# A change to a kernel

A Trainium2 kernel in raw Bass. Each change is traced through the code before it is run; then its result is given, and at the end why.

## The inputs

From the reference program:

~~~python
D_MODEL = 1024
BATCH = 1
SEQ = 256
DEPTH = 2
DN_HEADS = 4
DN_HEAD_DIM = 128
DN_WIDTH = DN_HEADS * DN_HEAD_DIM
DN_CONV = 4
DN_CHUNK = 64
SWA_HEADS = 8
SWA_HEAD_DIM = 64
SWA_WIDTH = SWA_HEADS * SWA_HEAD_DIM
DILATED_CONFIGS = ((128, 1), (512, 4), (2048, 16))
ATTN_BLOCK = 128
ROPE_THETA = 500000.0
ROPE_DIM = SWA_HEAD_DIM // 4
D_MIX = DN_WIDTH + SWA_WIDTH
IN_SPLITS = (3 * DN_WIDTH, DN_WIDTH, DN_HEADS, DN_HEADS, SWA_WIDTH, SWA_WIDTH, SWA_WIDTH)
IN_WIDTH = sum(IN_SPLITS)
D_FF = 2816
FFN_CONV = 3
NORM_EPS = 1e-6
DEPTH_2 = 1
HEAD_DIM = D_MODEL // 16
GLA_HEADS = 4
GLA_DK = HEAD_DIM // 2
GLA_DV = HEAD_DIM
GLA_GATE_RANK = 16
GLA_GATE_TAU = 16.0
GLA_CHUNK = 64
CONV_CH = 4 * HEAD_DIM
CONV_GROUPS = 4
CONV_WIDTH = 31
DIFF_HEADS = 4
DIFF_D = HEAD_DIM
Q_BLOCK = 128
D_MIX_2 = GLA_HEADS * GLA_DV + CONV_CH + DIFF_HEADS * 2 * DIFF_D
N_IN = sum(IN_SPLITS_2)
N_GROUPS = 4
EXPERTS_PER_GROUP = 4
N_EXPERTS = N_GROUPS * EXPERTS_PER_GROUP
TOP_K = 2
def setup_inputs(seed=0):
    out = dict(first_inputs(seed))
    for name, value in second_inputs(seed + 1).items():
        if name != "x":
            out[name + "_2"] = value
    return out
def setup_inputs(seed=0):
    import zlib
    import numpy as np
    out = dict(_drawn_inputs(seed))
    spreads = {}
    factors = {'post_ffn_norm': 2.752,
     'mix_norm_g_2': 5.645,
     'gla_gate_b_2': 8.0,
     'gla_norm_g_2': 42.7,
     'conv_b_2': 29.059,
     'conv_norm_g_2': 200.0,
     'conv_norm_b_2': 200.0,
     'diff_qnorm_g_2': 8.0,
     'diff_knorm_g_2': 8.0,
     'diff_lq2_2': 8.0,
     'diff_lk2_2': 8.0,
     'diff_subln_g_2': 153.756,
     'ffn_norm_g_2': 16.119,
     'router_group_b_2': 109.532,
     'router_expert_b_2': 135.128}
    for name, (base, spread) in spreads.items():
        noise = np.random.default_rng([zlib.crc32(name.encode()), seed]).standard_normal(out[name].shape)
        drawn = base * np.exp(spread * noise) if base else spread * noise
        out[name] = __import__('jax').numpy.asarray(drawn.astype(out[name].dtype))
    for name, factor in factors.items():
        out[name] = (out[name] * factor).astype(out[name].dtype)
    return out
~~~

## The kernel

This version passes the check below. Parts that the changes do not touch are left out, as marked.

~~~python
from contextlib import ExitStack
import concourse.bass as bass
import numpy as np
from concourse import mybir
ALU = mybir.AluOpType
ACT = mybir.ActivationFunctionType
AX_X = mybir.AxisListType.X
F32 = mybir.dt.float32
F32R = mybir.dt.float32r
P = 128
S = 256
NT = S // P
D = 1024
KD = D // P
DEPTH = 2
# ... lines 16 to 18 left out
FF = 2816
NP_FF = FF // P
# ... lines 21 to 26 left out
GB = 16
# ... lines 28 to 35 left out
SLOTS = 3
T_Z, T_BQ, T_BV, T_WOUT, T_UP = 12, 16, 24, 28, 36
DOWN_LAG = 2
LAYER_TILES = T_UP + 3 * NP_FF
T2 = DEPTH * LAYER_TILES
# ... lines 41 to 49 left out
assert RING % SLOTS == 0 and LAYER_TILES % RING == 0 and DENSE_TILES % RING == 0 and T_UP % RING == 0
# ... lines 51 to 86 left out
GLU_LOOPS = (NP_FF - PEEL) // PAIRS
assert (NP_FF - PEEL) % PAIRS == 0 and SLOTS == 3
CREDITS = PAIRS
HALF = D // 2
MIX_ORDER = (4, 5, 6, 7, 0, 1, 2, 3)
LAYER_SUMS = (2, 4)
# ... lines 93 to 109 left out
    at, out = 0, {}
# ... lines 111 to 119 left out
A_COLS, A_W = columns(
    ("pre", KD), ("conv", 12 * CONV), ("onorm", 1), ("alog", 1), ("dt", 1), ("wba", KD * 64))
F_COLS, F_W = columns(("pre", KD), ("conv", NP_FF * 2 * FCONV), ("bias", NP_FF * 2))
# ... lines 123 to 130 left out
        self.engine, self.sem, self.start, self.n = engine, sem, start, 0
# ... lines 132 to 140 left out
        self.sem, self.start = sem, start
# ... lines 142 to 145 left out
        self.region, self.width, self.at = region, width, 0
# ... lines 147 to 154 left out
def block_program(nc, xt, wtiles, etiles, consts, packa, packf, packb, packp, out):
    v, a, pl, t = nc.vector, nc.scalar, nc.gpsimd, nc.tensor
    ctx = ExitStack()
    with ctx:
# ... lines 159 to 169 left out
        def sem(name):
            return ctx.enter_context(nc.semaphore(name))
        x = sb("x", NT, D)
# ... lines 173 to 175 left out
        ring = sb("ring", SLOTS, 1024)
# ... lines 177 to 179 left out
        w_both, w_hi, w_lo = split("w", SLOTS, 1024)
# ... lines 181 to 193 left out
        sizes = {"region": ARENA, "h": D * NT, "y": D * NT}
# ... lines 195 to 205 left out
        post_mix, post_ffn = region[:, 0:D], region[:, 2 * D:3 * D]
# ... lines 207 to 251 left out
        assert ar.at >= 3 * D
# ... lines 253 to 281 left out
        ar.at = SORTED
# ... lines 283 to 323 left out
        at = 0
# ... lines 325 to 332 left out
        y_parts = [over("y_parts0", "y", 0, 2, D), over("y_parts1", "h", 0, 2, D)]
# ... lines 334 to 337 left out
        def raw_slot(n):
            i = raw_place(n)
            if i < SLOTS:
                return ring[:, i, :]
# ... lines 342 to 351 left out
        def token_sums(banks, c):
            return psum[:, banks[c]:banks[c] + 2, :].rearrange("p b d -> p (b d)")
# ... lines 354 to 365 left out
        def turned(banks, k, part=slice(0, S)):
            at = k % (KD // 2) // 2 * S
            return bank[banks[k // (KD // 2)] + k % 2][:, at + part.start:at + part.stop]
        def cc(name, i=0, w=None, rows_=slice(0, P)):
# ... lines 370 to 372 left out
        def pa_(name, i=0, w=1, rows_=slice(0, P)):
            return pa[rows_, A_COLS[name][0] + i:A_COLS[name][0] + i + w]
        def pf_(name, i=0):
            return pf[:, bass.ds(F_COLS[name][0] + i, 1)]
        def pb_(name, i=0, w=1, rows_=slice(0, P)):
            return pb[rows_, B_COLS[name][0] + i:B_COLS[name][0] + i + w]
        ident, ones, bd64, eps = cc("ident"), cc("ones256")[:, 0:P], cc("bd64"), cc("eps")
        x_in, consts_in, masks_in, packb_in = [sem(f"x_in{c}") for c in range(NT)], sem("consts_in"), sem("masks_in"), sem("packb_in")
        packa_in, packf_in = sem("packa_in"), sem("packf_in")
        w_in = [sem(f"w_in{i}") for i in range(SLOTS)]
        hi_ready, lo_ready = sem("hi_ready"), sem("lo_ready")
        tile_done = sem("tile_done")
        dve_chain, pool_chain = sem("dve_chain"), sem("pool_chain")
        pre_sq, pre_part, pre_std, pre_inv, pre_scaled, pre_turned = (
            sem(f"pre_{n}") for n in ("sq", "part", "std", "inv", "scaled", "turned"))
        sums_done, post_sq, post_part, post_std, post_in = (
# ... lines 389 to 394 stand in the diff
        silu_ready = sem("silu_ready")
        sqk_ready = sem("sqk_ready")
        proj_evac = sem("proj_evac")
        ba_done = sem("ba_done")
        sp_act, sp_dve = sem("sp_act"), sem("sp_dve")
        beta_ready = sem("beta_ready")
        decay_ready = sem("decay_ready")
        rows_ready = sem("rows_ready")
        l2_sum, l2_std, l2_inv, l2_row, qk_ready = (sem(n) for n in ("l2_sum", "l2_std", "l2_inv", "l2_row", "qk_ready"))
        rope_rot, rope_used, rope_cos, rope_done = (
            sem(f"rope_{n}") for n in ("rot", "used", "cos", "done"))
        cols_done, cols_ready = sem("cols_done"), sem("cols_ready")
        bc_done, bc_act, bc_dve = sem("bc_done"), sem("bc_act"), sem("bc_dve")
        gam_ready, gb_ready, kbg_ready = sem("gam_ready"), sem("gb_ready"), sem("kbg_ready")
        gram_done, gram_used = sem("gram_done"), sem("gram_used")
# ... lines 410 to 426 left out
        dsq_ready, dn_sum, dn_std, dn_inv, dn_row, dn_ready = (sem(f"dn_{n}") for n in ("sq", "sum", "std", "inv", "row", "ready"))
# ... lines 428 to 430 left out
        pr_sub, pr_pos, pr_exp, pr_q, pr_ready = (sem(f"pr_{n}") for n in ("sub", "pos", "exp", "q", "ready"))
# ... lines 432 to 437 left out
        cm_done, cc_ready, csq_ready, cn_ready, conv_mix = (
            sem(f"conv_{n}") for n in ("mean", "centred", "sq", "norm", "mix"))
# ... lines 440 to 470 left out
        ex_lo = Again(tr_dve, DEPTH * 4)
        pt_done = Again(tr_done, DEPTH * 4)
        pt_ready = Again(gb_ready, DEPTH * 4)
        y_done = Again(att_pv, DEPTH * 8)
        y_hi = Again(rec_act, DEPTH * 7)
        y_lo = Again(att_pn, DEPTH * 8)
        sc_done = Again(rec_pe, DEPTH * 6)
        ex_add = Again(qk_ready, DEPTH * 4)
        e_in = [Again(w_in[i], DENSE_TILES // SLOTS * 16) for i in range(SLOTS)]
        e_in += [Again(x_in[c], 16) for c in range(NT)]
        e_in += [Again(sem(f"e_in{i}"), 0) for i in range(FEW_RAWS, RAWS)]
        out_done = sem("out_done")
        def second_tensor(pe, tile_in, product, wblock, project, project_two, project_tokens, token_product, lengths, spread, turn, keep_warm, transpose, scores):
            halves = bd64.rearrange("p (a b) -> p a b", b=64)[:, :, 0]
            pe.wait_ge(packb_in, 16)
# ... lines 486 to 492 stand in the diff
                            pe.wait_ge(cz_ready, CONV_VALUES.index(u - 4) + 1)
                        else:
                            pe.wait_ge(u_evac, evacuated(u - 4))
                    project(n, n % SLOTS, bank[u % 4][:, 0:S])
                elif u in U_TOKENS:
                    pair, half = divmod(U_TOKENS.index(u), 2)
                    if half == 0:
                        pe.wait_ge(u_evac, evacuated((U_DVA - 3, U_DVA - 1, U_DVA + 1)[pair]))
                    project_tokens(n, n % SLOTS, half, [bank[pair % 2 * 2 + c] for c in range(NT)])
                elif u in U_TAPS:
                    if u == U_TAPS[0]:
                        pe.wait_ge(cz_low, 2)
                        pe.wait_ge(st_copied, 2)
                    tile_in(n)
                    for i in range(KD):
# ... lines 508 to 521 left out
                if u == 3:
# ... lines 523 to 525 left out
                    t.matmul(bank[5][:, S:2 * S], pb_("gatew", 0, P, slice(0, GRANK)), g_lr[0:GRANK, :],
# ... lines 527 to 621 left out
            def out_part(i, both=range(NT)):
                k, n = MIX_ORDER_2[i], T2 + U_WOUT + i
                if 0 in both:
                    tile_in(n)
# ... lines 626 to 679 left out
            def gather(out_, k, first, end):
                for c in range(NT):
                    for part in range(2):
                        mm = t.matmul(out_, x_parts[:, part, c, k * P:(k + 1) * P], pm[:, c, first:end],
                                      start=c == 0 and part == 0, stop=c == NT - 1 and part == 1)
# ... lines 685 to 716 left out
            def expert_down(i, between=None):
# ... lines 718 to 724 left out
                for jj in range(DOWNS):
                    w_ = weights_in(E_AT[(p, e, UPS + jj)])
                    for n, b in enumerate(blocks_of(p)):
                        still = hid_both[:, :, hidden_place(i, n), jj * P:(jj + 1) * P]
                        for j in range(2):
                            mm = product(acc_bank(p, n, j), still, w_[:, :, j * HALF:(j + 1) * HALF],
# ... lines 731 to 744 left out
            def scatter(p, j, first, last):
                for c in range(NT):
                    for n, b in enumerate(blocks_of(p)):
                        for part in range(2):
                            mm = t.matmul(bank[TOKEN_SUMS + 2 * c + j], pmt[:, b, c * P:(c + 1) * P],
                                          y_parts[y_place(p, n)][:, part, j * HALF:(j + 1) * HALF],
                                          start=first and n == 0 and part == 0,
                                          stop=last and part == 1)
# ... lines 753 to 784 left out
        def second_scalar(act, pre_root, pre_hi, softplus, refill_hi):
            def refill(u):
                refill_hi(T2 // SLOTS, u)
# ... lines 788 to 796 left out
            def pair_decay(g):
                part = g_pr[:, 4 * g:4 * g + 4, :].rearrange("p r (b j) -> p r b j", j=GB)[:, :, :, 0:4 * g + 4]
                act.wait_ge(pr_sub, g + 1)
                a.activation(part, part, ACT.Relu).then_inc(pr_pos, 1)
                act.wait_ge(pr_pos, g + 1)
                a.activation(part, part, ACT.Exp, scale=-1.0).then_inc(pr_exp, 1)
# ... lines 803 to 813 left out
            for u in range(U_STEPS):
# ... lines 815 to 833 left out
                if u in AT:
                    refill(AT[u])
# ... lines 836 to 903 left out
            refill(U_WOUT)
# ... lines 905 to 910 left out
            refill(U_WOUT + 1)
            act.wait_ge(hn_sum, 3)
            a.activation(c_rms[:], bank[1][:, 0:8], ACT.Sqrt, bias=eps, scale=1.0 / 64).then_inc(hn_std, 1)
            refill(U_WOUT + 2)
            refill(U_WOUT + 3)
# ... lines 916 to 922 left out
            refill(U_WOUT + 4)
# ... lines 924 to 939 left out
            a.activation(r_std[:], r_len[:], ACT.Sqrt, bias=eps, scale=1.0 / D).then_inc(rt_std.sem, 1)
# ... lines 941 to 967 left out
            def result_hi(p):
                for n in range(len(blocks_of(p))):
                    for j in range(2):
                        expert_sums_in(act, p, n, j)
                        a.activation(y_parts[y_place(p, n)][:, 0, j * HALF:(j + 1) * HALF], acc_bank(p, n, j),
# ... lines 973 to 996 left out
        def second_vector(dve, pre_scale, pre_lo, softplus, refill_lo, part_lo):
            def refill(u):
                refill_lo(T2 // SLOTS, u)
# ... lines 1000 to 1004 left out
            v.tensor_tensor(thin_w_lo[:, 0:KD * GRANK], pb_("wglr", 0, KD * GRANK), thin_w_hi[:, 0:KD * GRANK].bitcast(F32),
                            ALU.subtract).then_inc(thin_lo, 1)
# ... lines 1007 to 1015 left out
            def parted(j):
                dve.wait_ge(cz_parted, j + 1)
                v.tensor_tensor(cz_lo[:, j, :], c_z[:, j, :], cz_hi[:, j, :].bitcast(F32), ALU.subtract).then_inc(cz_low, 1)
# ... lines 1019 to 1043 left out
            def query_decays():
                by_block = g_c[:].rearrange("p (b r) -> p b r", r=GB)
                dve.wait_ge(gc_ready, 1)
                v.tensor_tensor(g_qe[:, GB:].rearrange("p (b r) -> p b r", r=GB),
                                by_block[:, 0:NGB - 1, GB - 1].unsqueeze(2).to_broadcast([P, NGB - 1, GB]),
                                by_block[:, 1:NGB, :], ALU.subtract).then_inc(qe_ready, 1)
            def between_blocks(g):
                lo, hi = BETWEEN[g]
                dve.wait_ge(ge_ready, (2, 4, 5)[g])
                keys = slice(0, (hi - 1) * GB)
# ... lines 1054 to 1065 left out
            def by_key(row, g):
                part = row[:].rearrange("p (b j) -> p b j", j=GB)[:, :, 0:4 * g + 4]
                return part.unsqueeze(1).to_broadcast([P, 4, NGB, 4 * g + 4])
            def by_query(row, g):
                part = row[:].rearrange("p (b r) -> p r b", r=GB)[:, 4 * g:4 * g + 4, :]
                return part.unsqueeze(3).to_broadcast([P, 4, NGB, 4 * g + 4])
            def pairs_b(g):
# ... lines 1073 to 1075 left out
                v.tensor_tensor(pair_part(g), by_key(g_b, g), by_query(g_b, g), ALU.subtract).then_inc(pr_sub, 1)
# ... lines 1077 to 1114 left out
            def difference(j):
# ... lines 1116 to 1119 left out
                parts = (slice(0, P), slice(P, 3 * P))
                for c, part in enumerate(parts):
                    ch.mark(v.tensor_scalar(d_prob[:, 2 * j, part], d_prob[:, 2 * j, part],
                                            d_rz[:, 4 * j + c:4 * j + c + 1], None, ALU.mult))
                ch.dep()
                for c, part in enumerate(parts):
                    ins = v.scalar_tensor_tensor(d_prob[:, 2 * j, part], d_prob[:, 2 * j + 1, part],
                                                 d_rz[:, 4 * j + 2 + c:4 * j + 3 + c], d_prob[:, 2 * j, part],
                                                 ALU.mult, ALU.add)
                ins.then_inc(df_pn, 1)
            for u in range(U_STEPS):
# ... lines 1131 to 1134 left out
                if u == U_CONV + 4:
                    log_decays()
                    dve.wait_ge(lam_exp, 1)
                    ch.mark(v.scalar_tensor_tensor(nlam, lam_e[:, 1:2], -LAMBDA_INIT, lam_e[:, 0:1], ALU.add, ALU.subtract))
# ... lines 1139 to 1143 left out
                if u in AT:
                    refill(AT[u])
# ... lines 1146 to 1191 left out
            refill(U_WOUT)
# ... lines 1193 to 1212 left out
            refill(U_WOUT + 1)
            dve.wait_ge(hn_std, 3)
            v.reciprocal(c_inv, c_rms).then_inc(hn_inv, 1)
            refill(U_WOUT + 2)
            refill(U_WOUT + 3)
# ... lines 1218 to 1222 left out
            refill(U_WOUT + 4)
# ... lines 1224 to 1227 left out
            for c in range(NT):
                for j in range(2):
                    part = slice(j * HALF, (j + 1) * HALF)
                    sums_in(dve, 2 * DEPTH, c, j, T2 + U_EXP)
                    v.tensor_tensor(x[:, c, part], x[:, c, part], bank[SECOND_SUMS[c] + j], ALU.add).then_inc(x_half.sem, 1)
# ... lines 1233 to 1236 left out
            def parted_lo(c):
                dve.wait_ge(*xs_hi(c + 1))
                v.tensor_tensor(x_parts[:, 1, c, :], x[:, c, :], x_parts[:, 0, c, :].bitcast(F32), ALU.subtract).then_inc(xs_lo.sem, 1)
# ... lines 1240 to 1290 left out
            v.tensor_tensor(r_e[:], r_log[:, :, 0:NG], b4(r_max), ALU.subtract).then_inc(r_sub.sem, 1)
            def gathered_lo(out_, src, hi, k):
                dve.wait_ge(*ga_hi(k + 1))
                v.scalar_tensor_tensor(out_, src, pb_("ffn", k % KD), hi.bitcast(F32), ALU.mult, ALU.subtract).then_inc(ga_lo.sem, 1)
            def weight_lo(n):
                dve.wait_ge(*e_hi(n + 1))
                w_ = weight_slot(n)
                v.tensor_tensor(w_[:, 1], raw_slot(n), w_[:, 0].bitcast(F32), ALU.subtract).then_inc(e_lo.sem, 1)
# ... lines 1299 to 1302 left out
            def local_scores():
# ... lines 1304 to 1315 left out
                v.tensor_tensor(r_d, r_l2, r_l1, ALU.subtract).then_inc(r_sub.sem, 1)
# ... lines 1317 to 1344 left out
            def hidden_lo(i):
                p, e = STEPS[i]
                for n in range(len(blocks_of(p))):
                    at_ = hidden_place(i, n)
                    dve.wait_ge(*ex_hi(hidden_count(i - 1) + n + 1))
                    v.tensor_tensor(hid_lo[:, at_, :], bank[2 + n if p == 0 else 1][:, 0:S], hid_hi[:, at_, :].bitcast(F32),
                                    ALU.subtract).then_inc(ex_lo.sem, 1)
            def result_lo(p):
                for n in range(len(blocks_of(p))):
                    for j in range(2):
                        dve.wait_ge(*y_hi(finished(p - 1) + 2 * n + j + 1))
                        y_ = y_parts[y_place(p, n)][:, :, j * HALF:(j + 1) * HALF]
                        v.tensor_tensor(y_[:, 1], acc_bank(p, n, j), y_[:, 0].bitcast(F32), ALU.subtract).then_inc(y_lo.sem, 1)
# ... lines 1358 to 1379 left out
            for j in range(2):
                for c in range(NT):
                    part = slice(j * HALF, (j + 1) * HALF)
                    dve.wait_ge(*sc_done(2 * j + c + 1))
                    v.tensor_tensor(x[:, c, part], x[:, c, part], bank[TOKEN_SUMS + 2 * c + j], ALU.add).then_inc(ex_add.sem, 1)
# ... lines 1385 to 1390 left out
        def _(sp):
# ... lines 1392 to 1394 left out
            for s in range(SLOTS):
                sp.dma_start(ring[:, s, :], wtiles[s]).then_inc(w_in[s], 16)
            sp.dma_start(cst[:, C_FIRST:], consts[:, C_FIRST:]).then_inc(masks_in, 16)
            sp.dma_start(pb[:], packb).then_inc(packb_in, 16)
            for n in range(SLOTS, RING):
                sp.wait_ge(lo_ready, n - SLOTS + 1)
                sp.dma_start(ring[:, n % SLOTS, :], wtiles[n]).then_inc(w_in[n % SLOTS], 16)
            with sp.Fori(1, DENSE_TILES // RING) as r:
                for s in range(RING):
                    sp.wait_ge(lo_ready, r * RING + s - SLOTS + 1)
                    sp.dma_start(ring[:, s % SLOTS, :], wtiles[bass.ds(r * RING + s, 1)].rearrange("o p n -> (o p) n")
# ... lines 1406 to 1417 left out
            for j in range(2):
                for c in range(NT):
                    part = slice(j * HALF, (j + 1) * HALF)
                    sp.wait_ge(*ex_add(2 * j + c + 1))
                    sp.dma_start(out[:, c, part], x[:, c, part]).then_inc(out_done, 16)
            sp.wait_ge(out_done, 64)
        @block.tensor
        def _(pe):
            def tile_in(n):
                pe.wait_ge(lo_ready, n + 1)
            def product(out_, still, moving, first, last):
                t.matmul(out_, still[:, 0], moving[:, 0], start=first, stop=False)
                t.matmul(out_, still[:, 0], moving[:, 1], start=False, stop=False)
                return t.matmul(out_, still[:, 1], moving[:, 0], start=False, stop=last)
            def wblock(s, k):
                return w_both[:, :, s, k * P:(k + 1) * P]
            def token_product(banks, still, s, first, last, halves=range(NT)):
                for c in halves:
                    for j in range(2):
                        mm = product(bank[banks[c] + j], still[:, :, c * P:(c + 1) * P],
                                     w_both[:, :, s, j * HALF:(j + 1) * HALF], first, last)
                        if last and 2 * c + j < 2 * NT - 1:
                            mm.then_inc(sums_done, 1)
                if NT - 1 in halves:
                    mm.then_inc(tile_done, 1)
            def project(n, s, out_):
                tile_in(n)
# ... lines 1445 to 1454 stand in the diff
                                     k == 0, k == KD - 1)
                        if k == KD - 1:
                            mm.then_inc(tile_done, 1)
            def project_tokens(n, s, half, banks):
                tile_in(n)
                for c in range(NT):
                    here = slice(c * P, (c + 1) * P)
                    for i in range(KD // 2):
                        k, both = half * (KD // 2) + i, slice(i * S, (i + 1) * S)
                        mm = product(banks[c][:, 0:S], act_both[:, :, k, here], w_both[:, :, s, both], k == 0, k == KD - 1)
                mm.then_inc(tile_done, 1)
            def lengths(out_, x_part, select, first=True, last=True):
                n = select.shape[1]
                for c in range(NT):
                    mm = t.matmul(out_[:, c * n:(c + 1) * n], x_part[:, c * P:(c + 1) * P], select,
# ... lines 1470 to 1481 left out
            def turn(i, banks):
                for c in range(NT):
                    for g in range(2):
                        pe.wait_ge(pre_scaled, (i * NT + c) * 2 + g + 1)
                        for odd in range(2):
                            for k in range(g * KD // 2 + odd, (g + 1) * KD // 2, 2):
                                mm = transpose(turned(banks, k, slice(c * P, (c + 1) * P)), scaled[:, c, k * P:(k + 1) * P])
# ... lines 1489 to 1491 left out
                        keep_warm(2)
            def transpose(out_, in_):
                return t.transpose(out_, in_, ident)
            def scores(i, q, k, b):
                lo, j = 64 * (i % 2), i // 2
                t.matmul(b[:, 0:P], q[lo:lo + 64, j, 0:P], k[lo:lo + 64, j, 0:P], start=True, stop=True)
                return t.matmul(b[:, P:3 * P], q[lo:lo + 64, j, P:S], k[lo:lo + 64, j, :], start=True, stop=True)
            pe.wait_ge(consts_in, 16)
            keep_warm(24)
            turn(0, LAYER_SUMS)
            def layer(l):
                pe.wait_ge(packa_in, l * 16 + 16)
                for n in range(T_WOUT):
                    if 4 <= n < T_Z + 4:
                        pe.wait_ge(conv_ready, l * 12 + n - 3)
# ... lines 1507 to 1513 stand in the diff
                        project(l * LAYER_TILES + n, n % SLOTS, bank[n % 4][:, 0:S])
                    else:
                        project_tokens(l * LAYER_TILES + n, n % SLOTS, n % 2, [bank[n // 2 * 2 % 4 + c] for c in range(NT)])
                    if n == T_Z - 1:
                        pe.wait_ge(thin_lo, l + 1)
                        for k in range(KD):
                            mm = product(bank[4][0:64, S:2 * S], thin_both[:, :, k * 64:(k + 1) * 64], act_both[:, :, k, :],
                                         k == 0, k == KD - 1)
                        mm.then_inc(ba_done, 1)
                    if T_Z <= n < T_BQ:
                        for i in range(2 * (n - T_Z), 2 * (n - T_Z) + 2):
                            pe.wait_ge(sqk_ready, l * 8 + i + 1)
                            mm = lengths(bank[6][:, 2 * i:2 * i + 2], sqk[:, i, :], ones[:, 0:1])
                        if n == T_BQ - 1:
                            mm.then_inc(l2_sum, 1)
# ... lines 1529 to 1666 left out
                def out_part(i, halves=range(NT)):
                    k, n = MIX_ORDER[i], T_WOUT + i
                    if 0 in halves:
                        tile_in(l * LAYER_TILES + n)
                        pe.wait_ge(mix_lo, l * KD + i + 1)
                    token_product(LAYER_SUMS, act_both[:, :, k, :], n % SLOTS, i == 0, i == KD - 1, halves)
# ... lines 1673 to 1683 left out
                for c in range(NT):
                    for i in range(KD - SLOTS, KD):
                        out_part(i, (c,))
                keep_warm(14)
                turn(2 * l + 1, LAYER_SUMS)
                def step(r, k, p, q, up=True, down=True, start=False, stop=False, halves=range(NT)):
                    if up:
                        pe.wait_ge(ffn_free, l * NP_FF + p + 1)
                        for w in range(2):
                            project(r * SLOTS + (k + w), (k + w) % SLOTS, bank[UP_BANKS[2 * q + w]][:, 0:S])
                        k = k + 2
                    if down:
                        if 0 in halves:
                            tile_in(r * SLOTS + k)
                            pe.wait_ge(hid_done, l * NP_FF + p + 1)
# ... lines 1699 to 1705 stand in the diff
                    step(r0 + (p - 1), 1, p, p % PAIRS, start=p == DOWN_LAG)
                with pe.Fori(0, GLU_LOOPS) as i:
                    for q in range(PAIRS):
                        step(r0 + i * PAIRS + (q + PEEL - 1), 1, i * PAIRS + (q + PEEL), q)
                for c in range(NT):
                    for p in range(NP_FF, NP_FF + DOWN_LAG):
                        step(r0 + (NP_FF - 1), 1 + p - NP_FF, p, p % PAIRS, up=False, stop=p == NP_FF + DOWN_LAG - 1, halves=(c,))
                keep_warm(14)
                turn(2 * l + 2, LAYER_SUMS)
            for l in range(DEPTH):
                layer(l)
            second_tensor(pe, tile_in, product, wblock, project, project_two, project_tokens, token_product, lengths, spread, turn, keep_warm, transpose, scores)
        @block.scalar
        def _(act):
            def make_hi(n, s, loads):
                act.wait_ge(w_in[s], loads * 16)
                a.activation(w_hi[:, s, :], ring[:, s, :], ACT.Copy).then_inc(hi_ready, 1)
# ... lines 1723 to 1725 left out
            def pre_root(i, c):
                for j in range(2):
                    at, part = 2 * c + j, slice(j * HALF, (j + 1) * HALF)
                    if i:
                        act.wait_ge(x_ready, (i - 1) * 4 + at + 1)
                    a.activation(gained[:, c, part], x[:, c, part], ACT.Square, accum_out=x_sum[:, at:at + 1]).then_inc(pre_sq, 1)
                    act.wait_ge(pre_sq, i * 4 + at + 1)
                    if j == 0:
                        a.activation(x_part[:, c:c + 1], x_sum[:, at:at + 1], ACT.Identity, bias=eps,
                                     scale=1.0 / D).then_inc(pre_part, 1)
                    else:
                        act.wait_ge(pre_part, i * NT + c + 1)
                        a.activation(x_rms[:, c:c + 1], x_sum[:, at:at + 1], ACT.Sqrt, bias=x_part[:, c:c + 1],
                                     scale=1.0 / D).then_inc(pre_std, 1)
            def pre_hi(at, gain, banks):
                for k in range(KD):
# ... lines 1742 to 1744 left out
                    else:
                        act.wait_ge(h_lo, at + k - 1)
                    a.activation(act_hi[:, k, :], turned(banks, k), ACT.Copy, scale=gain(k)).then_inc(h_hi, 1)
            def post_root(r, last, between=None):
                for c in range(NT):
                    if c == 1 and between:
                        between()
                    for j in range(2):
                        sums_in(act, r, c, j, last)
                        at = 2 * c + j
                        a.activation(scaled[:, c, j * HALF:(j + 1) * HALF], bank[LAYER_SUMS[c] + j], ACT.Square,
                                     accum_out=y_sum[:, at:at + 1]).then_inc(post_sq, 1)
                        act.wait_ge(post_sq, r * 4 + at + 1)
                        if j == 0:
                            a.activation(y_part[:, c:c + 1], y_sum[:, at:at + 1], ACT.Identity, bias=eps,
                                         scale=1.0 / D).then_inc(post_part, 1)
                        else:
                            act.wait_ge(post_part, r * NT + c + 1)
                            a.activation(y_rms[:, c:c + 1], y_sum[:, at:at + 1], ACT.Sqrt, bias=y_part[:, c:c + 1],
                                         scale=1.0 / D).then_inc(post_std, 1)
# ... lines 1765 to 1781 left out
            pre_hi(0, lambda k: pa_("pre", k), LAYER_SUMS)
            make_hi(2, 2, 1)
            def layer(l):
                def refill(n):
                    refill_hi(l * (LAYER_TILES // SLOTS), n)
# ... lines 1787 to 1792 left out
                for n in range(T_Z):
                    act.wait_ge(tile_done, l * LAYER_TILES + n + 1)
                    a.activation(qkvc[:, n, :], bank[n % 4][:, 0:S], ACT.Copy,
                                 scale=pa_("conv", n * CONV + CONV - 1)).then_inc(conv_first, 1)
                    refill(n)
                    if n == 0:
                        a.activation(thin_w_hi, pa_("wba", 0, KD * 64), ACT.Copy).then_inc(thin_hi, 1)
                    if n >= 1:
                        silu(n - 1)
                for n in range(T_Z, T_WOUT):
                    act.wait_ge(tile_done, l * LAYER_TILES + n + 1)
# ... lines 1804 to 1814 left out
                    if n == T_Z:
                        silu(T_Z - 1)
                        act.wait_ge(ba_done, l + 1)
                        softplus(0, l, bank[4][32:36, S:2 * S], pa_("dt", rows_=slice(32, 36)), 1.0, spt, 32, 36)
                    refill(n)
                    if n == T_Z:
                        a.activation(cols[32:36, 1, 0:1], pa_("alog", rows_=slice(32, 36)), ACT.Exp).then_inc(decay_ready, 1)
# ... lines 1822 to 1889 left out
                refill(T_WOUT)
# ... lines 1891 to 1893 left out
                for k in range(1, KD - SLOTS):
                    refill(T_WOUT + k)
                post_root(2 * l, l * LAYER_TILES + T_UP, lambda: refill(T_UP - 3))
# ... lines 1897 to 1899 left out
                refill(T_UP - 2)
                pre_hi(l * 16 + 8, lambda k: pf_("pre", k), LAYER_SUMS)
                refill(T_UP - 1)
                def step(r, k, p, q, up=True, down=True, late=False):
                    if up:
                        act.wait_ge(gelu_done, l * NP_FF + p + 1)
                        act.wait_ge(hid_done, l * NP_FF + p + 1)
                        for w, dst in enumerate((glu_g, glu_v)):
                            act.wait_ge(tile_done, r * SLOTS + (k + w + 1))
                            a.activation(dst[:, q, :], bank[UP_BANKS[2 * q + w]][:, 0:S], ACT.Identity,
                                         scale=pf_("conv", p * 6 + w * 3 + 2), bias=pf_("bias", p * 2 + w)).then_inc(glu_first, 1)
                            refill_hi(r, k + w)
                        act.wait_ge(glu_ready, l * NP_FF + p + 1)
                        a.activation(glu_a[:, q, :], glu_g[:, q, :], ACT.Gelu_apprx_tanh).then_inc(gelu_done, 1)
                        k = k + 2
                    if down and not late:
                        refill_hi(r, k)
                    if up:
                        act.wait_ge(prod_done, l * NP_FF + p + 1)
                        a.activation(last_hi if late else hid_hi[:, q, :], glu_p[:, q, :], ACT.Copy).then_inc(hi_done, 1)
                    if late:
                        refill_hi(r, k)
                r0 = l * (LAYER_TILES // SLOTS) + T_UP // SLOTS
                for p in range(DOWN_LAG):
                    step(r0, 2 * p, p, p % PAIRS, down=False)
                for p in range(DOWN_LAG, PEEL):
                    step(r0 + (p - 1), 1, p, p % PAIRS)
                with act.Fori(0, GLU_LOOPS - 1) as i:
                    for q in range(PAIRS):
                        step(r0 + i * PAIRS + (q + PEEL - 1), 1, i * PAIRS + (q + PEEL), q)
                for p in range(NP_FF - PAIRS, NP_FF):
                    step(r0 + (p - 1), 1, p, p % PAIRS, late=p == NP_FF - 1)
                a.activation(credit[:, 19:20], eps, ACT.Sqrt)
                post_root(2 * l + 1, (l + 1) * LAYER_TILES)
                act.wait_ge(packa_in, l * 16 + 32)
                for c in range(NT):
                    pre_root(2 * l + 2, c)
                refill_hi(r0 + (NP_FF - 1), 1)
                pre_hi(l * 16 + 16, lambda k: pa_("pre", k), LAYER_SUMS)
                refill_hi(r0 + (NP_FF - 1), DOWN_LAG)
            for l in range(DEPTH):
                layer(l)
# ... lines 1942 to 1952 stand in the diff
            def pre_scale(i, c):
                dve.wait_ge(pre_std, i * NT + c + 1)
                v.reciprocal(x_inv[:, c:c + 1], x_rms[:, c:c + 1]).then_inc(pre_inv, 1)
                dve.wait_ge(pre_inv, i * NT + c + 1)
# ... lines 1957 to 1964 stand in the diff
            def result_gain(ch, r, c, post):
                for j in range(2):
                    part = slice(j * HALF, (j + 1) * HALF)
                    dve.wait_ge(post_sq, r * 4 + 2 * c + j + 1)
                    ch.mark(v.tensor_tensor(gained[:, c, part], bank[LAYER_SUMS[c] + j], post[:, part], ALU.mult))
            def result_add(ch, r, c):
                dve.wait_ge(post_std, r * NT + c + 1)
                ch.mark(v.reciprocal(y_inv[:, c:c + 1], y_rms[:, c:c + 1]))
                ch.dep()
                for j in range(2):
                    part = slice(j * HALF, (j + 1) * HALF)
                    v.scalar_tensor_tensor(x[:, c, part], gained[:, c, part], y_inv[:, c:c + 1], x[:, c, part],
                                           ALU.mult, ALU.add).then_inc(x_ready, 1)
            def residual(ch, r, i, post, between=None):
                for c in range(NT):
# ... lines 1980 to 1985 left out
            def softplus(step, ch, l, sp, lo, hi):
# ... lines 1987 to 1993 left out
                else:
                    dve.wait_ge(sp_dve, l * 2 + 2)
                    ch.mark(v.scalar_tensor_tensor(ab, u, -1.0, e, ALU.add, ALU.subtract))
# ... lines 1997 to 2003 left out
                    ch.mark(v.tensor_tensor(r, r, ab, ALU.subtract))
# ... lines 2005 to 2009 left out
            for n in range(2):
                make_lo(n, n)
            dve.wait_ge(packa_in, 16)
            pre_lo(0, lambda k: pa_("pre", k), LAYER_SUMS)
            make_lo(2, 2)
            def layer(l):
                ch = Chain(dve, dve_chain, l * DVE_LINKS)
                def refill(n):
                    refill_lo(l * (LAYER_TILES // SLOTS), n)
                for n in range(T_Z):
                    src, dst = bank[n % 4], qkvc[:, n, :]
                    dve.wait_ge(conv_first, l * 12 + n + 1)
                    for j in range(1, CONV):
                        if j > 1:
                            ch.dep()
                        ins = v.scalar_tensor_tensor(dst[:, j:], src[:, 0:S - j], pa_("conv", n * CONV + CONV - 1 - j),
# ... lines 2026 to 2029 left out
                    refill(n)
                    if n == 1:
                        dve.wait_ge(thin_hi, l + 1)
                        v.tensor_tensor(thin_w_lo, pa_("wba", 0, KD * 64), thin_w_hi.bitcast(F32), ALU.subtract).then_inc(thin_lo, 1)
# ... lines 2034 to 2054 left out
                for n in range(T_Z, T_WOUT):
# ... lines 2056 to 2075 left out
                    refill(n)
# ... lines 2077 to 2079 left out
                for i in range(DNH + 1):
                    if i < DNH:
                        dve.wait_ge(bc_act, l * 4 + i + 1)
                        for c in range(NT):
                            ins = v.scalar_tensor_tensor(gam[:, i, c * P:(c + 1) * P], bank[i % 2][:, c * P:(c + 1) * P],
                                                         cols[:, c, 32 + i:33 + i], cc("decmask"), ALU.subtract, ALU.add)
# ... lines 2086 to 2119 left out
                for lev in range(LEVELS):
                    if lev >= 1:
                        attend(lev - 1)
                    for g in range(2):
                        us = slice(4 * g, 4 * g + 4)
                        t_ps = bank[g][:, :].rearrange("p (u k) -> p u k", u=4)
                        u_ps = bank[6 + g][:, :].rearrange("p (u k) -> p u k", u=4)
                        if lev == 0:
                            eye = ident.unsqueeze(1).to_broadcast([P, 4, P])
                            dve.wait_ge(bl_ready, l * (LEVELS + 1) + g + 1)
                            v.tensor_tensor(uinv[:, us, :], eye, bl[:, 0, us, :], ALU.subtract)
                            dve.wait_ge(lev_x, l * 2 * LEVELS + g + 1)
                            v.tensor_tensor(tinv[:, us, :], eye, t_ps, ALU.subtract).then_inc(tu_ready, 1)
                        else:
                            dve.wait_ge(lev_y, l * 2 * (LEVELS - 1) + 2 * (lev - 1) + g + 1)
                            dve.wait_ge(tu_ready, l * 2 * LEVELS + 2 * (lev - 1) + g + 1)
                            if lev < LEVELS - 1:
                                v.tensor_tensor(tinv[:, us, :], tinv[:, us, :], t_ps, ALU.subtract)
                            v.tensor_tensor(uinv[:, us, :], uinv[:, us, :], u_ps, ALU.subtract).then_inc(tu_ready, 1)
# ... lines 2139 to 2141 left out
                v.tensor_tensor(resid[:], vb[:].rearrange("p (i c) k -> p i c k", c=NT)[:, :, 1, :],
                                bank[6][:, :].rearrange("p (i k) -> p i k", i=DNH), ALU.subtract).then_inc(rec_dve, 1)
                def gated(c):
                    half = ot[:, :, c * P:(c + 1) * P]
                    ch.mark(v.scalar_tensor_tensor(half, half, pa_("onorm"), zs[:, :, c * P:(c + 1) * P], ALU.mult, ALU.mult))
                dve.wait_ge(rec_act, l * 7 + 4)
                gated(0)
                for p in range(SWAH // 2):
                    part_lo(4 + p, mix, att_o, l * 8 + 2 * p + 2, mix_lo)
                dve.wait_ge(rec_act, l * 7 + 6)
                gated(1)
                dve.wait_ge(on_std, l + 1)
                v.reciprocal(on_rrms[:], on_rms[:]).then_inc(on_inv, 1)
                refill(T_WOUT)
                ch.dep()
                for k in range(DNH + 1):
                    if k < DNH:
                        dve.wait_ge(on_row, l * 4 + (k // 2 * 2 + 2))
                        v.tensor_tensor(mix[:, k, :], ot[:, k, :], bank[k // 2][:, k % 2 * S:k % 2 * S + S],
                                        ALU.mult).then_inc(mix_ready, 1)
                    if k >= 1:
                        part_lo(k - 1, mix, mix_hi, l * 4 + k, mix_lo)
                for k in range(1, KD - SLOTS):
# ... lines 2165 to 2173 stand in the diff
                    dve.wait_ge(ffn_free, l * NP_FF + p + 1 + CREDITS)
                    v.tensor_tensor(glu_p[:, q, :], glu_a[:, q, :], glu_v[:, q, :], ALU.mult).then_inc(prod_done, 1)
                def hidden_low(p, q, hi, lo):
                    dve.wait_ge(prod_done, l * NP_FF + p + 1)
                    dve.wait_ge(hi_done, l * NP_FF + p + 1)
                    v.tensor_tensor(lo, glu_p[:, q, :], hi.bitcast(F32), ALU.subtract).then_inc(hid_done, 1)
                def step(r, k, p, q, up=True, down=True, late=False):
                    if up:
                        for w, (dst, done) in enumerate(((glu_g, glu_ready), (glu_v, ffn_free))):
                            src = bank[UP_BANKS[2 * q + w]]
                            dve.wait_ge(glu_first, (l * NP_FF + p) * 2 + w + 1)
                            for j in range(1, FCONV):
                                if j > 1:
                                    dve.wait_ge(ffn_chain, (l * NP_FF + p) * FFN_LINKS + w + 1)
                                ins = v.scalar_tensor_tensor(dst[:, q, j:], src[:, 0:S - j], pf_("conv", p * 6 + w * 3 + 2 - j),
                                                             dst[:, q, j:], ALU.mult, ALU.add)
                                ins.then_inc(ffn_chain if j < FCONV - 1 else done, 1)
                            if late and w == 1:
                                hidden_part(p, q)
                            refill_lo(r, k + w)
                        k = k + 2
                    if late:
                        hidden_low(p, q, last_hi, last_lo)
                    if down:
                        refill_lo(r, k)
                    if up and not late:
                        hidden_part(p, q)
                        hidden_low(p, q, hid_hi[:, q, :], hid_lo[:, q, :])
                r0 = l * (LAYER_TILES // SLOTS) + T_UP // SLOTS
                for p in range(DOWN_LAG):
                    step(r0, 2 * p, p, p % PAIRS, down=False)
                for p in range(DOWN_LAG, PEEL):
                    step(r0 + (p - 1), 1, p, p % PAIRS)
                with dve.Fori(0, GLU_LOOPS - 1) as i:
                    for q in range(PAIRS):
                        step(r0 + i * PAIRS + (q + PEEL - 1), 1, i * PAIRS + (q + PEEL), q)
# ... lines 2210 to 2218 stand in the diff
                layer(l)
            second_vector(dve, pre_scale, pre_lo, softplus, refill_lo, part_lo)
        @block.gpsimd
        def _(pool):
            pool.dma_start(pa[:], packa[0]).then_inc(packa_in, 16)
            pl.memset(rows[:], 0.0).then_inc(zeroed, 1)
            pool.wait_ge(zeroed, 1)
            for q in range(PAIRS):
                pl.memset(credit[:, 3 * q:3 * q + 1], 0.0).then_inc(hid_done, 1)
                pl.memset(credit[:, 3 * q + 1:3 * q + 2], 0.0).then_inc(ffn_free, 1)
                pl.memset(credit[:, 3 * q + 2:3 * q + 3], 0.0).then_inc(gelu_done, 1)
            def second_zeros():
                pl.memset(c_z[:, :, 0:CW - 1], 0.0).then_inc(zeroed, 1)
                for b in range(0, NGB - 1, 3):
                    ins = pl.memset(g_ki[:, b:b + 3, :], 0.0)
# ... lines 2234 to 2239 left out
            def layer(l):
                ch = Chain(pool, pool_chain, l * POOL_LINKS)
                pool.wait_ge(h_lo, l * 16 + KD)
# ... lines 2243 to 2253 left out
                for lev in range(LEVELS):
# ... lines 2255 to 2257 left out
                    for us in (slice(0, DNH), slice(DNH, 2 * DNH)) if lev == 0 else (slice(0, 2 * DNH),):
# ... lines 2259 to 2272 left out
                pool.wait_ge(h_lo, l * 16 + 2 * KD)
# ... lines 2274 to 2326 left out
def kernel(**inputs):
# ... lines 2328 to 2342 left out
    packp = np.stack([np.broadcast_to(w[n][l], (P, D)) for l in range(DEPTH) for n in ("post_mix_norm", "post_ffn_norm")])
# ... lines 2344 to 2350 left out
    for l in range(DEPTH):
# ... lines 2352 to 2359 left out
        for p in range(NP_FF + DOWN_LAG):
            if p < NP_FF:
                parts.append(up[[p, NP_FF + p]])
            if p >= DOWN_LAG:
                parts.append(down[p - DOWN_LAG:p - DOWN_LAG + 1])
        put(packa[l], A_COLS, "pre", cols(w["pre_mix_norm"][l]))
# ... lines 2366 to 2375 left out
        put(packf[l], F_COLS, "pre", cols(w["pre_ffn_norm"][l]))
        put(packf[l], F_COLS, "conv", w["ffn_conv"][l].reshape(FCONV, 2, NP_FF, P).transpose(3, 2, 1, 0))
        put(packf[l], F_COLS, "bias", w["ffn_conv_bias"][l].reshape(2, NP_FF, P).transpose(2, 1, 0))
# ... lines 2379 to 2397 left out
    put(packa[DEPTH], A_COLS, "pre", cols(w["mix_norm_g_2"][0]))
# ... lines 2399 to 2413 left out
    arrays = {
        "xt": np.ascontiguousarray(w["x"][0].reshape(NT, P, D).transpose(1, 0, 2)),
# ... lines 2416 to 2419 left out
    out = nc.dram_tensor("out", (P, NT, D), F32, kind="ExternalOutput").ap()
    block_program(nc, *args, out)
    got = run_bass_kernel_spmd(nc, [arrays], core_ids=[0]).results[0]["out"]
    return got.transpose(1, 0, 2).reshape(1, S, D)
~~~

## The check

Each version is built for the chip and then run in the instruction-level simulator with its race detector on. The run must end, and the outputs must be finite and agree with the reference within bounds. A version can fail by a data race, a semaphore race, a deadlock, NaN or inf, wrong values, a read of memory that it has not written, or a refusal by the build. The simulator fills memory that was never written with NaN and refuses most reads of bytes that still belong to an earlier tile.

## Change 1, to the kernel above

~~~diff
--- before.py
+++ after.py
@@ -389,6 +389,7 @@
             sem(n) for n in ("sums_done", "post_sq", "post_part", "post_std", "post_in"))
         h_hi, h_lo = (sem(f"h_{n}") for n in ("hi", "lo"))
         thin_hi, thin_lo = sem("thin_hi"), sem("thin_lo")
+        early_half = sem("early_half")
         x_ready = sem("x_ready")
         mix_ready, mix_hi, mix_lo = (sem(f"mix_{n}") for n in ("ready", "hi", "lo"))
         conv_ready = sem("conv_ready")
@@ -486,7 +487,7 @@
             for u in range(U_STEPS):
                 n = T2 + AT[u] if u in AT else None
                 if u == 0:
-                    project_two(n, 0, (h_lo, DEPTH * 16))
+                    project_two(n, 0, (h_lo, DEPTH * 16), 2 * DEPTH)
                 elif 1 < u < U_DVA:
                     if u >= 4:
                         if u - 4 in CONV_VALUES:
@@ -1445,10 +1446,15 @@
                 for k in range(KD):
                     mm = product(out_, wblock(s, k), act_both[:, :, k, :], k == 0, k == KD - 1)
                 mm.then_inc(tile_done, 1)
-            def project_two(n, s, ready):
-                for j in range(2):
-                    tile_in(n + j)
+            def project_two(n, s, ready, norm):
+                tile_in(n)
+                if norm:
+                    pe.wait_ge(early_half, norm)
+                else:
+                    tile_in(n + 1)
                 for k in range(KD):
+                    if norm and k == KD // 2:
+                        tile_in(n + 1)
                     pe.wait_ge(ready[0], ready[1] + k + 1)
                     for j in range(2):
                         mm = product(bank[j][:, 0:S], wblock((s + j) % SLOTS, k), act_both[:, :, k, :],
@@ -1507,7 +1513,7 @@
                     elif n >= T_Z + 4:
                         pe.wait_ge(proj_evac, l * 16 + (n if n < T_BV else n | 1) - T_Z - 3)
                     if n == 0:
-                        project_two(l * LAYER_TILES, 0, (h_lo, l * 16))
+                        project_two(l * LAYER_TILES, 0, (h_lo, l * 16), 2 * l)
                     elif n == 1:
                         pass
                     elif n < T_BV:
@@ -1699,7 +1705,7 @@
                         token_product(LAYER_SUMS, last_both if stop else hid_both[:, :, q, :], k % SLOTS, start, stop, halves)
                 r0 = l * (LAYER_TILES // SLOTS) + T_UP // SLOTS
                 pe.wait_ge(ffn_free, l * NP_FF + 1)
-                project_two(r0 * SLOTS, 0, (h_lo, l * 16 + 8))
+                project_two(r0 * SLOTS, 0, (h_lo, l * 16 + 8), 2 * l + 1)
                 for p in range(1, DOWN_LAG):
                     step(r0, 2 * p, p, p % PAIRS, down=False)
                 for p in range(DOWN_LAG, PEEL):
@@ -1942,11 +1948,12 @@
             second_scalar(act, pre_root, pre_hi, softplus, refill_hi)
         @block.vector
         def _(dve):
-            def make_lo(n, s):
+            def make_lo(n, s, part=slice(0, D), done=lo_ready):
                 dve.wait_ge(hi_ready, n + 1)
-                v.tensor_tensor(w_lo[:, s, :], ring[:, s, :], w_hi[:, s, :].bitcast(F32), ALU.subtract).then_inc(lo_ready, 1)
-            def refill_lo(r, k):
-                make_lo(r * SLOTS + k + SLOTS, k % SLOTS)
+                v.tensor_tensor(w_lo[:, s, part], ring[:, s, part], w_hi[:, s, part].bitcast(F32),
+                                ALU.subtract).then_inc(done, 1)
+            def refill_lo(r, k, part=slice(0, D), done=lo_ready):
+                make_lo(r * SLOTS + k + SLOTS, k % SLOTS, part, done)
             def part_lo(k, src, hi, made, done):
                 dve.wait_ge(hi, made)
                 v.tensor_tensor(act_lo[:, k, :], src[:, k, :], act_hi[:, k, :].bitcast(F32), ALU.subtract).then_inc(done, 1)
@@ -1957,8 +1964,10 @@
                 for j in range(2):
                     part = slice(j * HALF, (j + 1) * HALF)
                     v.tensor_scalar(scaled[:, c, part], x[:, c, part], x_inv[:, c:c + 1], None, ALU.mult).then_inc(pre_scaled, 1)
-            def pre_lo(at, gain, banks):
+            def pre_lo(at, gain, banks, late=None):
                 for k in range(KD):
+                    if late and k == KD // 2 - 1:
+                        late()
                     dve.wait_ge(h_hi, at + k + 1)
                     v.scalar_tensor_tensor(act_lo[:, k, :], turned(banks, k), gain(k),
                                            act_hi[:, k, :].bitcast(F32), ALU.mult, ALU.subtract).then_inc(h_lo, 1)
@@ -2165,9 +2174,11 @@
                     refill(T_WOUT + k)
                 dve.wait_ge(post_in, l * 32 + 32)
                 residual(ch, 2 * l, 2 * l + 1, post_mix, lambda: refill(T_UP - 3))
-                refill(T_UP - 2)
+                r1 = l * (LAYER_TILES // SLOTS)
+                refill_lo(r1, T_UP - 2, slice(0, HALF), early_half)
                 dve.wait_ge(packf_in, l * 16 + 16)
-                pre_lo(l * 16 + 8, lambda k: pf_("pre", k), LAYER_SUMS)
+                pre_lo(l * 16 + 8, lambda k: pf_("pre", k), LAYER_SUMS,
+                       lambda: refill_lo(r1, T_UP - 2, slice(HALF, D)))
                 refill(T_UP - 1)
                 def hidden_part(p, q):
                     dve.wait_ge(gelu_done, l * NP_FF + p + 1 + CREDITS)
@@ -2210,9 +2221,10 @@
                 for p in range(NP_FF - PAIRS, NP_FF):
                     step(r0 + (p - 1), 1, p, p % PAIRS, late=p == NP_FF - 1)
                 residual(ch, 2 * l + 1, 2 * l + 2, post_ffn)
-                refill_lo(r0 + (NP_FF - 1), 1)
+                refill_lo(r0 + (NP_FF - 1), 1, slice(0, HALF), early_half)
                 dve.wait_ge(packa_in, l * 16 + 32)
-                pre_lo(l * 16 + 16, lambda k: pa_("pre", k), LAYER_SUMS)
+                pre_lo(l * 16 + 16, lambda k: pa_("pre", k), LAYER_SUMS,
+                       lambda: refill_lo(r0 + (NP_FF - 1), 1, slice(HALF, D)))
                 refill_lo(r0 + (NP_FF - 1), DOWN_LAG)
                 assert ch.n == DVE_LINKS, ("DVE_LINKS", ch.n)
             for l in range(DEPTH):
~~~

### Trace

1. Hunks in order.
 - Semaphores: adds `early_half`, one more `sem(...)`.
 - `second_tensor`, u == 0: `project_two` gets `norm = 2 * DEPTH = 4`.
 - `project_two`: before the loop it waits for `tile_in(n)` and `early_half >= norm`. `tile_in(n + 1)` moves to k == 4 when `norm` is nonzero. With `norm == 0` both tile waits precede the loop. Banks 0 and 1 are written.
 - Layer call: `norm = 2 * l`. FFN call: `norm = 2 * l + 1`.
 - `make_lo`/`refill_lo`: gain a column `part` and a `done` semaphore; they touch `ring`, `w_hi`, `w_lo`.
 - `pre_lo`: gains a `late` callback, run at k == 3.
 - DVE before the FFN, and at the layer's end: the low part of one weight tile is made as two 512-column halves.

2. Which tile is split? `refill_lo(r1, T_UP - 2, ...)` calls `make_lo(r * 3 + 34 + 3, 34 % 3)`. For l = 0 that is tile 37, slot 1. The FFN pair is `r0 * SLOTS` = 36 and 37, slots 0 and 1. Tile 36 still comes whole from `refill(T_UP - 3)`: 33 + 3 = 36, slot 0. At the layer's end, `(r0 + 21) * 3 + 1 + 3` with r0 = 12 gives 103, slot 1. LAYER_TILES is 36 + 66 = 102, so 103 is the second tile of the next layer's pair. For l = 1, r0 = 46 and the tile is 67 * 3 + 4 = 205 = T2 + 1. The split tile is always the pair's second, which is the one whose wait moved.

3. Do the counts of `early_half` match?
 - Only DVE raises it, once per split.
 - Layer 0 before the FFN gives 1, against wait 2 * 0 + 1 = 1.
 - Layer 0's end gives 2, against layer 1's wait 2 * 1 = 2.
 - Layer 1 before the FFN gives 3, against wait 3. Its end gives 4, against second_tensor's wait 4.
 - Layer 0's first call has norm 0 and takes the old path, where `make_lo(0, 0)` and `make_lo(1, 1)` carry the default `lo_ready`.
 - The splits lie outside every `Fori`, and nothing clears the semaphore. Each value has one producer event.

4. Does `lo_ready` still count one per tile, in order? The first half signals `early_half` and not `lo_ready`; the second half uses the default. For l = 0: tile 36 brings 37, the late half of tile 37 brings 38, and `refill(T_UP - 1)` (tile 38) brings 39. At the layer's end, tile 102 comes from the last step's down refill, 103 from the late half, and 104 from `refill_lo(..., DOWN_LAG)`. No count is skipped or doubled, so the `tile_in` and SP thresholds keep their meaning.

5. Which columns does PE read before the full wait? `wblock(s, k)` is `w_both[:, :, s, k * P:(k + 1) * P]`.
 - k = 0 reads columns 0 to 127 and k = 3 reads 384 to 511. HALF is 512, so all of that lies in the early half.
 - k = 4 starts at 512, and `tile_in(n + 1)` stands before it.
 - The high part comes from ACT. The early half follows `dve.wait_ge(hi_ready, n + 1)`, so `early_half` carries that order to PE.
 - At k == 4 the earlier `early_half` wait and the new `lo_ready` wait together cover all columns.

 While PE reads columns 0 to 511 of slot 1, DVE may be writing columns 512 to 1023 of `w_lo`. The bytes are disjoint, and `product` takes part 0 and part 1 as separate contiguous operands.

6. Could the late half overwrite or read something reused?
 - Write: the old slot 1 tile (34 before the FFN) must be out of use. `out_part` puts its `tile_done` on the product with c = 1, the last reader. The body of `refill_hi` is among the left-out lines, but each half has the same `hi_ready` wait as the former whole write, so it starts no earlier relative to ACT.
 - Read: `ring` slot 1 is reloaded by SP only after `lo_ready` reaches the tile's count. That now comes from the second half. The first half is an earlier instruction on VectorE, whose queue the Trainium skill describes as strict FIFO, and each op waits for the pipe to empty after the one before. The signal on the later op therefore follows the earlier op's reads.
 - `w_hi` slot 1: ACT must have the tile loaded into the ring again, and that load is gated by the same `lo_ready`.

7. Can the delay close a cycle? At k = 3 DVE waits only for `hi_ready >= n + 1`. ACT issues `refill(T_UP - 2)` before `pre_hi`, and `refill_hi(r0 + (NP_FF - 1), 1)` before the second `pre_hi`. So that count arrives before any `h_hi` of this pass, and the first half already needed it. ACT's `pre_hi` waits for `h_lo` of earlier k only, which DVE has produced for k = 0 to 2 before `late`. PE at k = 4 waits for the late half, which DVE issues before its k = 3 product part. SP's reload of slot 1 is later, and `pre_hi` does not need it; ACT's next refill (slot 2, tile 38) needs `lo_ready >= 36`, long reached. No loop of waits exists.

8. Did the old `tile_in(n + 1)` protect banks 0 and 1 or `act_both`? PE may now start bank 1 before that tile is finished.
 - At the mix end, `mix[:, k, :]` reads `bank[k // 2]`; `out_part` waits `mix_lo`, whose increments follow those reads on DVE.
 - At the layer's end, the last down step waits `hid_done >= l * 22 + 24`: 22 products plus the two initial credits, with DOWN_LAG 2. All DVE reads of the up banks come before the last `hidden_low`. PAIRS is left out; if it is 2, as this balance suggests, the wait is complete. The FFN call also keeps `ffn_free`.
 - The high and low activations are still gated by `h_lo` at each k.
 - `turned` with (2, 4) reads banks 2 to 5, disjoint from 0 and 1.

9. Are operands and names sound? The halves are [128, 512] SBUF tensors, same start partition, unit stride. `r1` equals the expression in `refill`. Both lambdas run at once inside `pre_lo`, with `r0` and `r1` already bound. `part` as a keyword in `make_lo` does not clash. Calls from `second_vector` use the defaults. `ch.n` gains no mark, so the `DVE_LINKS` assertion holds. `tile_done` still comes at k = 7 from each product.

10. Is there a semaphore to spare? The core has 256 hardware semaphores, of which some are reserved. The code reuses many through `Again`, so the pool may be tight, and the full list is left out. No total can be formed, and no printed line shows an overflow. This remains a residual risk for the build.

11. Weighing: tile numbers, counts, column ranges and wait order all agree. The riskiest new access is PE reading columns 0 to 511 of slot 1 while DVE makes columns 512 to 1023. It is closed by `pe.wait_ge(early_half, norm)` before the loop and `tile_in(n + 1)` at k == KD // 2. The forecast is that the version passes, with the unseen semaphore total as the main doubt.

Verdict before the run: it passes the check (chance of passing: 91 in 100).

### Result

The version passed the check. It also gave the right result on a Trainium2 chip.

## Why change 1 passed

A near version failed with a data race:

~~~text
RaceCondition: Single-core race (core 0)
READ(ring) without proper synchronization with prior op WRITE(ring) that updates w_in1 to 224, but this READ only waited on w_in1 >= 208. The prior op is SDMA packets on HWDGE queue of SP (qSPDynamicHW) engines 0,1,2,3,4,5,6,7,8,9,10,11,12,13,14,15 (#45 on engine 0).
Prior Instruction I-121 :  SP DMACopy out=[dt.float32@ring_set+1024:[[3072, 128], [1, 1024]], R64[SP_bcreg0_lo:SP_bcreg0_hi]] in=[dt.float32@wtiles_set:R[SP_tmp_119][[1024, 128], [1, 1024]], R64[SP_bcreg0_lo:SP_bcreg0_hi]] queue=qSPDynamicHW mode=Copy oob_is_err=True cce_op=AluOpType.bypass single_packet=False ant_dge_precooked=True  update:S[w_in1]+=16
[cut]
~~~

From that version to this one (the hunks that bear on the fault; one other is left out):

~~~diff
--- before.py
+++ after.py
@@ -1448,9 +1448,12 @@
                 mm.then_inc(tile_done, 1)
             def project_two(n, s, ready, norm):
-                for j in range(2):
-                    tile_in(n + j)
+                tile_in(n)
+                if norm:
+                    pe.wait_ge(early_half, norm)
+                else:
+                    tile_in(n + 1)
                 for k in range(KD):
                     if norm and k == KD // 2:
-                        pe.wait_ge(late_half, norm)
+                        tile_in(n + 1)
                     pe.wait_ge(ready[0], ready[1] + k + 1)
                     for j in range(2):
@@ -2173,8 +2176,8 @@
                 residual(ch, 2 * l, 2 * l + 1, post_mix, lambda: refill(T_UP - 3))
                 r1 = l * (LAYER_TILES // SLOTS)
-                refill_lo(r1, T_UP - 2, slice(0, HALF))
+                refill_lo(r1, T_UP - 2, slice(0, HALF), early_half)
                 dve.wait_ge(packf_in, l * 16 + 16)
                 pre_lo(l * 16 + 8, lambda k: pf_("pre", k), LAYER_SUMS,
-                       lambda: refill_lo(r1, T_UP - 2, slice(HALF, D), late_half))
+                       lambda: refill_lo(r1, T_UP - 2, slice(HALF, D)))
                 refill(T_UP - 1)
                 def hidden_part(p, q):
@@ -2219,8 +2222,8 @@
                     step(r0 + (p - 1), 1, p, p % PAIRS, late=p == NP_FF - 1)
                 residual(ch, 2 * l + 1, 2 * l + 2, post_ffn)
-                refill_lo(r0 + (NP_FF - 1), 1, slice(0, HALF))
+                refill_lo(r0 + (NP_FF - 1), 1, slice(0, HALF), early_half)
                 dve.wait_ge(packa_in, l * 16 + 32)
                 pre_lo(l * 16 + 16, lambda k: pa_("pre", k), LAYER_SUMS,
-                       lambda: refill_lo(r0 + (NP_FF - 1), 1, slice(HALF, D), late_half))
+                       lambda: refill_lo(r0 + (NP_FF - 1), 1, slice(HALF, D)))
                 refill_lo(r0 + (NP_FF - 1), DOWN_LAG)
                 assert ch.n == DVE_LINKS, ("DVE_LINKS", ch.n)
~~~

The place most easily broken is `ring` slot 1 between the two half subtractions. SP reloads a slot on `lo_ready` alone: `sp.wait_ge(lo_ready, r * RING + s - SLOTS + 1)`. For tile 40, the next user of slot 1 after tile 37, that is `lo_ready >= 38`.

In the passing version the first half of tile 37 raises only `early_half`. The default `done=lo_ready` falls on the second half, so 38 arrives after both halves have read `ring`. PE matches this with `pe.wait_ge(early_half, norm)` for columns 0 to 511 and `tile_in(n + 1)` from k = 4.

The near version gave the first half `lo_ready` and the second half `late_half`. Count 38 then came with columns 512 to 1023 unread, and SP could overwrite them. The message fits exactly: tile 37 is the 13th load of slot 1 (13 × 16 = 208), tile 40 the 14th (224), and I-121 writes `ring_set+1024`, slot 1. The reading instruction is cut, so its being the late half of tile 37 is likely. The layer-end split had the same order; that place is not run. The deciding rule comes from the code: `lo_ready` is also the slot's release to SP, and so belongs on the last reader.

The trace in hindsight. Steps 4 and 6 decided it: the late half carries `lo_ready`, and SP's reload waits for that count. Step 6 has one false clause: "each op waits for the pipe to empty after the one before". The Trainium skill's VectorE page limits this: an op that is not held starts earlier. The halves and the parts between them start at partition 0, so the start-quadrant rule gives no hold. The in-order queue remains.

Step 10's doubt is settled: the build took the extra semaphore. Step 8 guessed PAIRS = 2. Steps 6 and 7 leaned on the left-out `refill_hi` body, and step 2's "T2 + 1" on the unprinted `AT`. Other recounts hold: tiles 37, 103, 205; `early_half` 1 to 4; `hid_done` l * 22 + 24.

To carry over. When a producer step is split in two, list everyone who waits on its old semaphore, the loader that reuses the source buffer included. Where the loader waits on that semaphore alone and its counts are kept as they were, it must stay on the half that reads the source last, and an early signal, if there is one, must go on another semaphore.
